# A change to a kernel

A Trainium2 kernel in Tile. Each change is traced through the code before it is run; then its result is given, and at the end why.

## The inputs

From the reference program:

~~~python
D_MODEL = 1024
BATCH = 1
SEQ = 1024
DEPTH = 2
DEC_BATCH = 8
DEC_SEQ = 8
PAST_LEN = 1024
PAGE_SIZE = 128
N_EVEN = (DEPTH + 1) // 2
N_ODD = DEPTH // 2
EPS = 1e-6
A_HEADS = 4
A_DK = 64
A_DV = 128
A_WIDTH = A_HEADS * A_DV
A_QK = A_HEADS * A_DK
A_GATE_RANK = 16
A_GATE_NORM = 16.0
A_CHUNK = 64
B_WIDTH = D_MODEL // 2
B_CONV = 31
EVEN_IN = 2 * A_QK + A_WIDTH + A_GATE_RANK + A_WIDTH + 2 * B_WIDTH
EVEN_OUT = A_WIDTH + B_WIDTH
C_PATTERNS = ((128, 1), (512, 4), (2048, 16))
C_GROUPS = len(C_PATTERNS)
C_HEADS = 4
C_DH = 64
C_QKV = 3 * C_GROUPS * C_HEADS * C_DH
C_WIDTH = C_HEADS * C_DH
C_QBLOCK = 128
D_GROUPS = 4
D_DH = 64
D_WIDTH = D_GROUPS * D_DH
D_CHUNK = 128
ODD_IN = C_QKV + 2 * D_WIDTH
ODD_OUT = C_WIDTH + D_WIDTH
N_BUCKETS = 32
MAX_DIST = 2048
D_FF = 2816
FFN_CONV = 3
kernel_name = "hybrid_gla_conformer_dilated_gmlp_step"
~~~

The reference program's inputs, by name, type and shape:

~~~text
x_prompt: float32 [1, 1024, 1024]
x_sample: float32 [8, 8, 1024]
state_gla: float32 [1, 8, 4, 64, 128]
state_conv_b: float32 [1, 8, 30, 512]
cache_c_w128: float32 [1, 8, 128, 2, 4, 64]
cache_c_w512: float32 [1, 8, 512, 2, 4, 64]
cache_c_w2048: float32 [1, 8, 1024, 2, 4, 64]
state_ffn_conv: float32 [2, 8, 2, 5632]
norm_pre_mix: float32 [2, 1024]
norm_post_mix: float32 [2, 1024]
norm_pre_ffn: float32 [2, 1024]
norm_post_ffn: float32 [2, 1024]
w_in_even: float32 [1, 1024, 2576]
w_gate2: float32 [1, 16, 256]
b_gate: float32 [1, 256]
gla_norm: float32 [1, 128]
conv_b_w: float32 [1, 31, 512]
conv_b_b: float32 [1, 512]
ln_b_g: float32 [1, 512]
ln_b_b: float32 [1, 512]
w_out_even: float32 [1, 1024, 1024]
w_in_odd: float32 [1, 1024, 2816]
rel_bias: float32 [32, 12]
sgu_ln_g: float32 [1, 256]
sgu_ln_b: float32 [1, 256]
sgu_w: float32 [1, 4, 128, 128]
sgu_b: float32 [1, 4, 128]
w_out_odd: float32 [1, 512, 1024]
w_up: float32 [2, 1024, 5632]
ffn_dw_w: float32 [2, 3, 5632]
ffn_dw_b: float32 [2, 5632]
w_down: float32 [2, 2816, 1024]
~~~

## The kernel

This version passes the check below. Parts that the changes do not touch are left out, as marked.

~~~python
import math
from contextlib import ExitStack
import numpy as np
import concourse.bass as bass
import concourse.tile as tile
from concourse import mybir
F32 = mybir.dt.float32
F32R = mybir.dt.float32r
I8 = mybir.dt.int8
AF = mybir.ActivationFunctionType
ALU = mybir.AluOpType
AX = mybir.AxisListType
PSUM = bass.MemoryType.PSUM
DRAM = bass.MemoryType.DRAM
P = 128
D = 1024
KT = D // P
SEQ = 1024
DB = 8
DS = 8
NS = DB * DS
# ... lines 22 to 56 left out
    for lv in range(7):
# ... lines 58 to 89 left out
    same, back = q == k, q - 4 == k
# ... lines 91 to 95 left out
class Half:
    def __init__(self, idx):
        self.i = idx
        self.t0 = 512 * idx
        self.ns = NS if idx else 0
        self.n = 512 + self.ns
        self.pieces = [(0, 288), (288, 288)] if idx else [(0, 512)]
        self.blocks = [(b * P, P) for b in range(4)] + ([(512, NS)] if idx else [])
class Kern:
    def __init__(self, ctx, tc, I, O):
        self.tc, self.nc, self.I, self.O = tc, tc.nc, I, O
        self.uid = 0
        pool = lambda name, **kw: ctx.enter_context(tc.tile_pool(name=name, **kw))
        self.cp = pool("cp", bufs=1)
        self.dp = pool("dp", bufs=1, space=DRAM)
        self.ar = [pool("arA", bufs=24), pool("arB", bufs=24)]
        self.wp = pool("wp", bufs=3)
        self.ap = pool("ap", bufs=10)
        self.fp = pool("fp", bufs=2)
        self.np_ = pool("np", bufs=1)
        self.mp = pool("mp", bufs=2)
        self.pg = pool("pg", bufs=4, space=PSUM)
        self.pn = pool("pn", bufs=1, space=PSUM)
# ... lines 119 to 124 stand in the diff
    def at(self, h, shape, dt=F32, name="a"):
        return self.ar[h.i].tile(shape, dt, tag="u", name=self.nm(name))
    def mt(self, shape, tag, dt=F32, bufs=None):
        return self.mp.tile(shape, dt, tag=tag, name=self.nm(tag), bufs=bufs)
    def wk(self, i, shape, dt=F32):
        return self.mp.tile(shape, dt, tag=f"w{i}", name=self.nm(f"w{i}"), bufs=1)
    def psm(self):
        return self.pm.tile([P, 512], F32, tag="m", name=self.nm("m"))
    def psn(self):
        return self.pn.tile([P, 512], F32, tag="n", name=self.nm("n"))
    def dram(self, shape, name):
        return self.dp.tile(shape, F32, tag=self.nm(name), name=self.nm(name))
    def dma(self, out, in_):
        self.nc.scalar.dma_start(out, in_)
# ... lines 139 to 142 left out
    def tt(self, out, a, b, op):
        self.nc.vector.tensor_tensor(out=out, in0=a, in1=b, op=op)
# ... lines 145 to 148 left out
    def gts(self, out, a, s1, s2, op0=ALU.mult, op1=ALU.add):
# ... lines 150 to 154 left out
    def copy(self, out, in_):
        self.rr += 1
        if self.rr % 2:
# ... lines 158 to 164 left out
        self.nc.tensor.matmul(out, l, r, start=start, stop=stop)
    def rstd(self, out, in_, scale):
# ... lines 167 to 172 stand in the diff
        self.dma(self.ident, I["c_id"])
        self.ones = cp.tile([P, P], F32, name="ones")
# ... lines 175 to 182 left out
        self.bm = cp.tile([NS, DB], F32, name="bm")
# ... lines 184 to 188 left out
        rows = self.at(self.halves[0], [P, P], name="rows")
        names = [("norm_pre_mix", 16), ("norm_post_mix", 16), ("norm_pre_ffn", 16), ("norm_post_ffn", 16),
# ... lines 191 to 193 left out
        for n, k in names:
            self.dma(rows[r0:r0 + k, :], I[n].rearrange("a (k p) -> (a k) p", p=P))
# ... lines 196 to 214 left out
        for l in range(2):
            dw = cp.tile([P, 4, 2 * NFF], F32, name=f"dw{l}")
            for q in range(2):
                rw = self.at(self.halves[0], [88, P], name="rw")
# ... lines 219 to 223 left out
                self.tr(ps[:, :88], rw)
# ... lines 225 to 229 left out
        self.fst = cp.tile([P, 2 * NFF, NS // 4], F32, name="fst")
# ... lines 231 to 234 left out
    def chunk(self, w, k0, nk, c0, m):
        raw = self.wp.tile([P, 8, P], F32, tag="raw", name=self.nm("raw"), bufs=2)
        whi = self.wp.tile([P, 8, P], F32R, tag="whi", name=self.nm("whi"))
        wlo = self.wp.tile([P, 8, P], F32R, tag="wlo", name=self.nm("wlo"))
        self.wdma(raw[:, :nk, :m], w[k0 * P:(k0 + nk) * P, c0:c0 + m].rearrange("(k p) m -> p k m", p=P))
        self.gts(whi[:, :nk, :m], raw[:, :nk, :m], 1.0, 0.0)
        self.tt(wlo[:, :nk, :m], raw[:, :nk, :m], whi[:, :nk, :m].bitcast(F32), ALU.subtract)
        return whi, wlo
    def gemm(self, h, hs, w, k0, c0, m):
        nk = len(hs)
        whi, wlo = self.chunk(w, k0, nk, c0, m)
        ps = [self.pg.tile([P, 512], F32, tag="g", name=self.nm("g")) for _ in h.pieces]
        for k in range(nk):
            for j, (wt, e) in enumerate(((whi, 0), (whi, 1), (wlo, 0))):
# ... lines 249 to 254 stand in the diff
            hi = self.at(h, [P, h.n], F32R, "hi")
            lo = self.at(h, [P, h.n], F32R, "lo")
        else:
            hi = tag_pool.tile([P, h.n], F32R, tag="act", name=self.nm("hi"))
            lo = tag_pool.tile([P, h.n], F32R, tag="act", name=self.nm("lo"))
        self.acopy(hi, src)
        self.tt(lo, src, hi.bitcast(F32), ALU.subtract)
        return hi, lo
    def sq_add(self, h, ss, src, k):
        if k == 0:
            self.act(ss, src, AF.Square)
            return
        sq = self.np_.tile([P, h.n], F32, tag="sq", name=self.nm("sq"), bufs=1)
        self.act(sq, src, AF.Square)
        self.nc.gpsimd.tensor_tensor(out=ss, in0=ss, in1=sq, op=ALU.add)
    def new_ss(self, h):
        return self.np_.tile([P, h.n], F32, tag="ss", name=self.nm("ss"), bufs=1)
    def rb(self, h, ss):
        nb = len(h.blocks)
        ps = self.psn()
        for b, (c0, sz) in enumerate(h.blocks):
            self.mm(ps[:sz, b:b + 1], ss[:, c0:c0 + sz], self.ones[:, :1], True, True)
        r = self.np_.tile([P, 8], F32, tag="r", name=self.nm("r"), bufs=1)
        self.rstd(r[:, :4], ps[:, :4], 1.0 / D)
        if h.ns:
            self.rstd(r[:NS, 4:5], ps[:NS, 4:5], 1.0 / D)
        rb = self.np_.tile([P, h.n], F32, tag="rb", name=self.nm("rb"), bufs=1)
        for part in ([0, 1, 2, 3], [4]):
            if part[0] >= nb:
                continue
            pb = self.psn()
            for b in part:
                c0, sz = h.blocks[b]
                dg = self.np_.tile([P, P], F32, tag="dg", name=self.nm("dg"), bufs=2)
                self.ts(dg[:sz, :sz], self.ident[:sz, :sz], r[:sz, b:b + 1], 0.0, ALU.mult, ALU.add)
# ... lines 290 to 295 left out
    def pre_norm(self, h, xt, ss, name, l):
        rb = self.rb(h, ss)
        out = []
        for k in range(KT):
            self.stt(xt[k], xt[k], self.v(name, l * KT + k), rb, ALU.mult, ALU.mult)
            out.append(self.split(h, xt[k]))
        return out
    def post_norm(self, h, y, ss, xs, name, l, xnew):
        rb = self.rb(h, ss)
        ss2 = None
        for k in range(KT):
            xl = self.np_.tile([P, h.n], F32, tag="xl", name=self.nm("xl"), bufs=1)
            self.dma(xl, xs[k])
            self.stt(y[k], y[k], self.v(name, l * KT + k), rb, ALU.mult, ALU.mult)
            self.tt(y[k], y[k], xl, ALU.add)
            if xnew is not None:
                if ss2 is None:
                    ss2 = self.new_ss(h)
                self.sq_add(h, ss2, y[k], k)
                self.dma(xnew[k], y[k])
        return ss2
    def load_x(self, h, xs):
        I = self.I
        xp = I["x_prompt"][0]
        xt = [self.at(h, [P, h.n], name="x") for _ in range(KT)]
        for part in range(2):
# ... lines 322 to 326 left out
            if h.ns:
                xsb = self.at(h, [NS, 512], name="xsb")
                self.dma(xsb, I["x_sample"].rearrange("b s d -> (b s) d")[:, part * 512:part * 512 + 512])
                pss = self.psm()
            for kk in range(4):
# ... lines 332 to 335 left out
                self.copy(xt[k][:, :512], ps)
                if h.ns:
                    self.tr(pss[:, kk * NS:(kk + 1) * NS], xsb[:, kk * P:(kk + 1) * P])
# ... lines 339 to 341 left out
        ss = self.new_ss(h)
# ... lines 343 to 359 left out
    def out_proj(self, h, mo, w, wk0=0):
        hs = [self.split(h, t) for t in mo]
        y = []
        ss = self.new_ss(h)
        for m in range(KT):
            ps = self.gemm(h, hs, w, wk0, m * P, P)
            t = self.at(h, [P, h.n], name="y")
            for q, (p0, pw) in enumerate(h.pieces):
                self.acopy(t[:, p0:p0 + pw], ps[q][:, :pw])
            self.sq_add(h, ss, t, m)
            y.append(t)
        return y, ss
    def ffn_state(self, l):
        h = self.halves[1]
        src = self.I["state_ffn_conv"][l].rearrange("b r c -> (b r) c")
        for g in range(11):
            nt = 4
            rw = self.wk(3, [16, 512])
# ... lines 378 to 419 left out
    def ffn(self, h, hs, l):
        parts = [[0, 1, 2, 3], [4, 5, 6, 7], [8, 9, 10, 11], [12, 13, 14, 15], [16, 17, 18], [19, 20, 21]]
        acts = {}
        y = None
        for j in parts[0]:
            acts[j] = self.ffn_up(h, hs, l, j)
        ss = None
        for pi, part in enumerate(parts):
            nxt = parts[pi + 1] if pi + 1 < len(parts) else []
            if nxt:
                acts[nxt[0]] = self.ffn_up(h, hs, l, nxt[0])
            if y is None:
                y = [self.at(h, [P, h.n], name="y") for _ in range(KT)]
            if not nxt:
                ss = self.new_ss(h)
            for m in range(KT):
                ps = self.gemm(h, [acts[j] for j in part], self.I["w_down"][l], part[0], m * P, P)
                for q, (p0, pw) in enumerate(h.pieces):
                    dst = y[m][:, p0:p0 + pw]
                    if pi == 0:
                        self.acopy(dst, ps[q][:, :pw])
                    else:
                        self.tt(dst, dst, ps[q][:, :pw], ALU.add)
                if not nxt:
                    self.sq_add(h, ss, y[m], m)
            for j in nxt[1:]:
                acts[j] = self.ffn_up(h, hs, l, j)
        return y, ss
    def ffn_rows(self, l):
# ... lines 449 to 472 stand in the diff
            off = 30 if h.i else 0
# ... lines 474 to 482 stand in the diff
                if w1 < pw:
                    self.stt(usn[:, c, :], th[:, w1:pw], 1.0, ga[:, w1:pw], ALU.add, ALU.mult)
            if not h.i:
                nc.gpsimd.tensor_copy(self.uhalo[:, c, :], u[:, 482:512])
# ... lines 487 to 492 stand in the diff
                t = self.at(h, [m, h.n], name=nme)
                for q, (p0, pw) in enumerate(h.pieces):
                    self.acopy(t[:, p0:p0 + pw], ps[q][:m, :pw], sc)
# ... lines 496 to 502 stand in the diff
        st["us"] = [self.at(h, [P, DB, 38], name="us") for _ in range(4)]
        for c in range(4):
            self.nc.vector.tensor_copy(st["us"][c][:, :, 30:], st["usn"][:, c, :].rearrange("p (b s) -> p b s", s=8))
        for q in range(2):
            rw = self.wk(3, [P, 512])
            self.dma(rw[:120, :], src[q * 120:(q + 1) * 120, :])
            for c in range(4):
                ps = self.psm()
                self.tr(ps[:, :120], rw[:120, c * P:(c + 1) * P])
                self.copy(st["us"][c][:, 4 * q:4 * q + 4, :30], ps[:, :120].rearrange("p (b r) -> p b r", r=30))
        ps = self.psm()
        for c in range(4):
            self.tr(ps[:30, c * P:(c + 1) * P], st["u"][c][:, 512:542])
        ob = self.wk(3, [P, 512])
        self.copy(ob[:30, :], ps[:30, :])
        self.dma(O["p_conv_b"][0, 0], ob[:30, :])
        ps = self.psm()
        for c in range(4):
            self.tr(ps[:NS, c * P:(c + 1) * P], st["usn"][:, c, :])
        ob = self.wk(3, [P, 512])
        self.copy(ob[:NS, :], ps[:NS, :])
        for b in range(DB):
            self.dma(O["s_conv_b"][0, b, 22:30, :], ob[b * 8:(b + 1) * 8, :])
        self.dma(O["s_conv_b"][0, :, 0:22, :], I["state_conv_b"][0, :, 8:30, :])
    def conv(self, h, st):
        out = []
        for c in range(4):
            u = st["u"][c]
            t = self.at(h, [P, h.n], name="cv")
            tw = lambda k: self.cvw[:, c, k:k + 1]
            bias = self.v("conv_b_b", c)
            if not h.i:
# ... lines 535 to 540 stand in the diff
                self.ts(t[:, :512], u[:, 30:], tw(30), bias, ALU.mult, ALU.add)
                self.ts(tsv, us[:, :, 30:], tw(30), bias, ALU.mult, ALU.add)
# ... lines 543 to 548 stand in the diff
            for c in range(4):
# ... lines 550 to 555 stand in the diff
            z = self.wk(1, [P, 512])
            th = self.wk(2, [P, 512])
            for c in range(4):
                self.act(z[:, c * sz:(c + 1) * sz], pb[:, c * sz:(c + 1) * sz], AF.Identity,
                         scale=self.lnh[:, c:c + 1], bias=self.lnh[:, 4 + c:5 + c])
            self.act(th[:, :4 * sz], z[:, :4 * sz], AF.Tanh)
# ... lines 562 to 568 stand in the diff
        ag = self.mt([P, 2], "ag")
# ... lines 570 to 574 left out
    def gates(self, h, glr):
        out = []
        for hp in range(2):
            t = self.at(h, [P, h.n], name="ga")
            for q, (p0, pw) in enumerate(h.pieces):
                ps = self.psm()
                self.mm(ps[:, :pw], self.wg2[:, hp * P:(hp + 1) * P], glr[:, p0:p0 + pw], True, True)
# ... lines 582 to 584 left out
        for hp in range(2):
# ... lines 586 to 588 left out
        for hp in range(2):
# ... lines 590 to 594 left out
    def gla(self, h, st):
        nc = self.nc
# ... lines 597 to 602 stand in the diff
            self.dma(t, st["r"][c])
            for p0, pw in h.pieces:
                th = self.wk(2, [P, 512])
# ... lines 606 to 611 stand in the diff
                t = self.at(h, [P, h.n], name=n)
                self.dma(t, st[n][hp])
                dst.append(t)
        groups = [h.blocks[:2], h.blocks[2:4]] + ([h.blocks[4:]] if h.ns else [])
        AT = {}
        def pairs(lv):
            for gi, grp in enumerate(groups):
                sz = grp[0][1]
                if sz < P and lv > 2:
                    continue
                nb = len(grp)
                ps = [self.psm() for _ in range(2)]
                for bi, (c0, _) in enumerate(grp):
                    for hp in range(2):
                        for e in range(2):
                            rs = slice(64 * e, 64 * e + 64)
                            o = (2 * bi + hp) * sz
                            self.mm(ps[e][:sz, o:o + sz], k[hp][rs, c0:c0 + sz], q[hp][rs, c0:c0 + sz], True, True)
                for e in range(2):
                    if lv < 0:
                        AT[gi, e] = self.at(h, [P, 512], name="AT")
                    w = 2 * nb * sz
                    pv = ps[e][:sz, :w].rearrange("p (h t) -> p h t", t=sz)
                    av = AT[gi, e][:sz, :w].rearrange("p (h t) -> p h t", t=sz)
                    if lv < 0:
                        mk = self.ident[:sz, :sz].unsqueeze(1).to_broadcast([sz, 2 * nb, sz])
                        self.tt(av, pv, mk, ALU.mult)
# ... lines 639 to 650 stand in the diff
        tb = [self.at(h, [P, h.n], name="tot") for _ in range(2)]
# ... lines 652 to 658 stand in the diff
            for hp in range(2):
                qv = q[hp][:, :n].rearrange("p (n two b) -> p n two b", two=2, b=B)
                kv = k[hp][:, :n].rearrange("p (n two b) -> p n two b", two=2, b=B)
                tv = tot[hp][:, :n // B].rearrange("p (n two) -> p n two", two=2)
                self.tt(qv[:, :, 1, :], qv[:, :, 1, :], tv[:, :, 0].unsqueeze(2).to_broadcast([P, nb, B]), ALU.mult)
                self.tt(kv[:, :, 0, :], kv[:, :, 0, :], tv[:, :, 1].unsqueeze(2).to_broadcast([P, nb, B]), ALU.mult)
                nt = tb[hp][:, off:off + nb]
                self.tt(nt, tv[:, :, 0], tv[:, :, 1], ALU.mult)
                nxt.append(nt)
            tot = nxt
# ... lines 669 to 674 stand in the diff
                self.dma(vc[:, c, :sz], st["v"][c][:, c0:c0 + sz])
# ... lines 676 to 678 left out
            vt = self.wk(5, [P, 512])
            self.copy(vt[:sz, :], ps[:sz, :])
            ps = self.psm()
            for hp in range(2):
# ... lines 683 to 688 stand in the diff
                for hd in range(4):
                    r0, hp = 64 * (hd % 2), hd // 2
                    o = po[hd % 2][:, hp * P:(hp + 1) * P]
                    self.mm(o, atile(b, hd), vt[:, hd * P:(hd + 1) * P], True, S is None)
                    if S is not None:
# ... lines 694 to 700 left out
                for hp in range(2):
                    if S is None:
                        nc.vector.tensor_copy(Sn[:, hp, :], pk[:, hp * P:(hp + 1) * P])
                    else:
                        self.stt(Sn[:, hp, :], S[:, hp, :], tot[hp][:, b:b + 1], pk[:, hp * P:(hp + 1) * P],
                                 ALU.mult, ALU.add)
# ... lines 707 to 712 stand in the diff
                self.act(sq[:sz, hd * P:(hd + 1) * P], po[hd % 2][:sz, (hd // 2) * P:(hd // 2 + 1) * P], AF.Square,
                         accum_out=ss[:sz, hd:hd + 1])
            self.rstd(ss[:sz, :], ss[:sz, :], 1.0 / P)
            on = self.wk(3, [P, 512])
            for e in range(2):
# ... lines 718 to 733 stand in the diff
        for hp in range(2):
            for bg in range(2):
                t = self.at(h, [P, 4, P], name="S0")
                self.dma(t, I["state_gla"][0, 4 * bg:4 * bg + 4, 2 * hp:2 * hp + 2].rearrange("b h k v -> (h k) b v"))
                S0[hp, bg] = t
        qm = []
        for hd in range(4):
            r0, hp = 64 * (hd % 2), hd // 2
            t = self.at(h, [P, DB * NS], name="qm")
            nc.gpsimd.memset(t, 0.0)
            for b in range(DB):
                nc.vector.tensor_copy(t[r0:r0 + 64, b * NS + b * DS:b * NS + (b + 1) * DS],
                                      q[hp][r0:r0 + 64, c0 + b * DS:c0 + (b + 1) * DS])
            qm.append(t)
        for hd in range(4):
            r0, hp = 64 * (hd % 2), hd // 2
            o = po[hd % 2][:NS, hp * P:(hp + 1) * P]
            self.mm(o, atile(hd), vt[:NS, hd * P:(hd + 1) * P], True, False)
            for b in range(DB):
                self.mm(o, qm[hd][:, b * NS:(b + 1) * NS], S0[hp, b // 4][:, b % 4, :],
                        False, b == DB - 1)
        for hp in range(2):
            for bg in range(2):
                km = self.at(h, [NS, 4, P], name="km")
# ... lines 758 to 770 left out
        I = self.I
# ... lines 772 to 789 left out
    def sgu_consts(self, h):
        nc, I = self.nc, self.I
# ... lines 792 to 804 left out
        if h.ns:
# ... lines 806 to 808 left out
            for g in range(4):
                wb = self.wk(2, [NS, NS])
# ... lines 811 to 813 left out
                self.tt(wb, wb, smask, ALU.mult)
                ps = self.psm()
                self.tr(ps[:NS, :NS], wb)
                self.copy(wsb[:, g, :], ps[:NS, :NS])
# ... lines 818 to 825 left out
    def in_odd(self, h, hs):
        O = self.O
        w = self.I["w_in_odd"][0]
        st = {}
        zq = {}
        zk = {}
        zv = {}
# ... lines 833 to 839 stand in the diff
                    t = self.at(h, [P, h.n], name="qkv")
# ... lines 841 to 851 left out
                    if kind == 0:
                        zq[g, hp] = self.dram([P, h.n], "zq")
                        self.dma(zq[g, hp], t)
                        continue
# ... lines 856 to 868 left out
                    if tb:
# ... lines 870 to 876 stand in the diff
                            self.dma(zv[g, hp][:512].rearrange("(b p) c -> p b c", p=P), rows)
                        if blks:
                            dst = out[:, e, 2 * hp:2 * hp + 2, :].rearrange("(b p) h d -> p b (h d)", p=P)
                            self.dma(dst, rows[:, blks[0]:, :])
                    if h.ns:
                        pt = self.psm()
                        self.tr(pt[:NS, :P], t[:, 512:])
                        self.copy(srow[g][:, e, hp * P:(hp + 1) * P], pt[:NS, :P])
            if h.ns:
                name, n = (("s_kv128", 128), ("s_kv512", 512), ("s_kv2048", 1032))[g]
                for b in range(DB):
                    self.dma(O[name][0, b, n - 8:n].rearrange("s k h d -> s (k h d)"),
                             srow[g][8 * b:8 * b + 8].rearrange("p k c -> p (k c)"))
                st[f"vn{g}"] = self.dram([NS, 256], "vns")
                self.dma(st[f"vn{g}"], srow[g][:, 1, :])
        st["zq"], st["zk"], st["zv"] = zq, zk, zv
        for nme, c0 in (("du", 2304), ("dv", 2560)):
            st[nme] = []
            for e in range(2):
                ps = self.gemm(h, hs, w, 0, c0 + e * P, P)
                t = self.at(h, [P, h.n], name=nme)
                for q, (p0, pw) in enumerate(h.pieces):
                    self.act(t[:, p0:p0 + pw], ps[q][:, :pw], AF.Gelu_apprx_tanh)
                st[nme].append(t)
# ... lines 901 to 906 stand in the diff
                self.tr(ps[:sz, e * P:(e + 1) * P], st["dv"][e][:, c0:c0 + sz])
            vn = self.mt([P, 256], "kt", bufs=1)
            self.layer_norm(vn[:sz, :], ps[:sz, :256])
            self.tt(vn[:sz, :], vn[:sz, :], sgl[:sz, 0, :], ALU.mult)
# ... lines 911 to 916 stand in the diff
                self.mm(pm[64 * (g % 2):64 * (g % 2) + 64, (g // 2) * P:(g // 2) * P + sz],
                        vn[:sz, 64 * g:64 * g + 64], wt, True, True)
            for e in range(2):
                src = pm[:, e * P:e * P + sz]
                tmp = self.wk(2, [P, P])
                if sz == P:
                    self.tt(tmp, src, sgb[:, e, :], ALU.add)
                else:
                    self.tt(tmp[:, :sz].rearrange("p (b s) -> p b s", s=DS), src.rearrange("p (b s) -> p b s", s=DS),
# ... lines 926 to 932 stand in the diff
        sk = self.skew
# ... lines 934 to 942 left out
    def attention(self, h, st, prev):
# ... lines 944 to 949 left out
        nk = 2 if h.i else 1
        oc = []
        for hp in range(2):
# ... lines 953 to 968 left out
            for e in range(2):
                bias = self.bias_tile(h, 2 * hp + e)
                rs = slice(64 * e, 64 * e + 64)
                for x in range(4):
# ... lines 973 to 990 left out
                    for j in range(4):
                        for i, kk in enumerate(srcs):
# ... lines 993 to 998 stand in the diff
                    c0 = P if (x == 0 and not h.i) else 0
                    self.act(s[:, c0:256], s[:, c0:256], AF.Exp, bias=nmx[:, 0, e, x:x + 1],
# ... lines 1001 to 1007 stand in the diff
            self.dma(v0, st["zv"][0, hp][:512].rearrange("(b p) c -> p b c", p=P))
# ... lines 1009 to 1013 left out
            for e in range(2):
                for x in range(4):
# ... lines 1016 to 1021 left out
                    pts = self.wk(2 + (e * 4 + x) % 2, [P, 256])
                    self.copy(pts[:, first * P:], pt[:, first * P:256])
                    for i in range(first, 2):
# ... lines 1025 to 1027 left out
                            v = v0[:, x - 1, 64 * e:64 * e + 64]
                        else:
# ... lines 1030 to 1035 stand in the diff
                t = self.at(h, [P, 4, P], name="v1")
                self.dma(t, src["zv"][1, hp][:512].rearrange("(p r) c -> p r c", r=4))
                v1.append(t)
            v2 = []
            for j in range(4):
                t = self.at(h, [32 * nk, 4, P], name="v2")
# ... lines 1042 to 1046 left out
            for e in range(2):
                cs = slice(64 * e, 64 * e + 64)
                for x in range(4):
# ... lines 1050 to 1052 left out
                    for i in range(nk):
                        self.tr(pt[:, i * P:(i + 1) * P], s[:, 256 + i * P:256 + (i + 1) * P])
                    self.tr(pt[:g2w, 256:384], s[:, 256 + g1w:])
                    pts = self.wk(2 + (e * 4 + x) % 2, [P, 384])
                    self.copy(pts[:, :g1w], pt[:, :g1w])
                    self.copy(pts[:g2w, 256:384], pt[:g2w, 256:384])
                    for i in range(nk):
                        self.mm(po[cs, x * P:(x + 1) * P], v1[i][:, x, cs], pts[:, i * P:(i + 1) * P], i == 0, False)
# ... lines 1061 to 1071 stand in the diff
    def combine(self, stat, sela, selb):
        nc = self.nc
        xm = self.mt([P, 2, 4, 4, 4], "xm", bufs=1)
        for lay, mask in ((0, self.rm), (1, self.km)):
            src = stat[:, lay].rearrange("p s h b -> p b (s h)").unsqueeze(2).to_broadcast([P, 4, 4, 4])
            msk = mask.unsqueeze(1).unsqueeze(3).to_broadcast([P, 4, 4, 4])
            for b in range(4):
                self.tt(xm[:, lay, b], src[:, b], msk[:, b], ALU.mult)
# ... lines 1080 to 1084 left out
        oth = self.mt([P, 2, 2, 2, 4], "oth", bufs=1)
# ... lines 1086 to 1090 left out
        dd = self.mt([P, 2, 2, 8], "dd", bufs=1)
        mx = self.mt([P, 2, 8], "mx", bufs=1)
        own_m, oth_m = f(stat[:, :, 0]), f(oth[:, :, 0])
        self.tt(mx, own_m, oth_m, ALU.max)
        self.tt(dd[:, 0], own_m, mx, ALU.subtract)
# ... lines 1096 to 1105 left out
        nc, I = self.nc, self.I
# ... lines 1107 to 1142 left out
    def cache_pairs(self, h, b, e):
        I = self.I
        c1 = I["cache_c_w512"][0, b, :, e].rearrange("(m r) h d -> m r (h d)", r=4)
        c2 = I["cache_c_w2048"][0, b, :, e].rearrange("(m r) h d -> m r (h d)", r=16)
        for z in range(4):
# ... lines 1148 to 1154 left out
            yield z, 2, t
        t = self.at(h, [P, 2, 256], name="kc")
        self.dma(t[:, 0, :], I["cache_c_w128"][0, b, :, e].rearrange("m h d -> m (h d)"))
        yield 4, 1, t
    def sample_attention(self, h, st):
        nc = self.nc
        qs = self.at(h, [P, 6, NS], name="qs")
        kn = self.at(h, [P, 6, NS], name="kn")
        vn = [self.at(h, [NS, 2, 256], name="vn") for _ in range(2)]
        qb = []
        for g in range(3):
# ... lines 1166 to 1171 left out
            for hp in range(2):
                for e in range(2):
                    rs = slice(64 * e, 64 * e + 64)
                    c0 = (2 * hp + e) * 8
                    nc.vector.tensor_copy(t[rs, hp, :, c0:c0 + 8],
# ... lines 1177 to 1182 stand in the diff
            for bl in range(4):
                b = 4 * stk + bl
                rows = slice(32 * bl, 32 * bl + 32)
                ps = None
                for z, n, kc in self.cache_pairs(h, b, 0):
# ... lines 1188 to 1195 left out
                    for hp in range(2):
                        self.mm(ps[rows, :n * P], qb[g][:, hp, b, :], kT[:, :n, hp, :], hp == 0, hp == 1)
                    bank, c0 = z // 2, 256 * (z % 2)
                    w = n * P
                    if z == 4:
                        for g2 in range(3):
                            for hp in range(2):
                                self.mm(ps[rows, P + NS * g2:P + NS * g2 + NS], qb[g2][:, hp, b, :],
                                        kn[:, 2 * g2 + hp, :], hp == 0, hp == 1)
# ... lines 1205 to 1210 stand in the diff
            nc.vector.reduce_max(out=mx[:, 3:4], in_=mx[:, :3], axis=AX.X)
            self.ts(mx[:, 3:4], mx[:, 3:4], -1.0, 0.0, ALU.mult, ALU.add)
            sm = self.mt([P, 4], "ssm", bufs=1)
# ... lines 1214 to 1218 left out
            for i in range(3):
                self.ts(S[i], S[i], sm[:, 3:4], 0.0, ALU.mult, ALU.add)
# ... lines 1221 to 1226 left out
                else:
                    self.tr(pt[:, :P], S[i][:, :P])
                    for g in range(3):
                        self.tr(pt[:NS, (1 + g) * P:(2 + g) * P], S[i][:, P + NS * g:P + NS * g + NS])
# ... lines 1231 to 1236 stand in the diff
                for hp in range(2):
                    o = po[:, (hp * DB + b) * 16:(hp * DB + b) * 16 + 16]
# ... lines 1239 to 1244 left out
                            c = c - 512 * (z // 2) if z < 4 else 0
                            self.mm(o, vc[:, i, cs], t[:, c + qc:c + qc + 16], z == 0 and i == 0, False)
# ... lines 1247 to 1259 stand in the diff
            self.gdma(O["s_kv128"][0, b, :120], I["cache_c_w128"][0, b, 8:])
            self.gdma(O["s_kv512"][0, b, :504], I["cache_c_w512"][0, b, 8:])
            for q in range(4):
                self.gdma(O["s_kv2048"][0, b, 256 * q:256 * q + 256], I["cache_c_w2048"][0, b, 256 * q:256 * q + 256])
    def run(self):
        I, O = self.I, self.O
        A, B = self.halves
        self.consts()
        self.S = None
# ... lines 1269 to 1318 stand in the diff
        self.store_y(B, y)
# ... lines 1320 to 1322 left out
def kernel(**inputs):
    import concourse.bacc as bacc
    from concourse.bass_utils import run_bass_kernel_spmd
    nc = bacc.Bacc("TRN2", target_bir_lowering=False, num_devices=1)
    arrays, I, O = {}, {}, {}
# ... lines 1328 to 1331 left out
        I[name] = nc.dram_tensor(f"in_{name}", a.shape, mybir.dt.from_np(a.dtype), kind="ExternalInput").ap()
# ... lines 1333 to 1337 left out
    return tuple(r.results[0][f"out_{name}"] for name, _ in OUT_SHAPES)
~~~

## The check

Each version is built for the chip and then run in the instruction-level simulator with its race detector on. The run must end, and the outputs must be finite and agree with the reference within bounds. A version can fail by a data race, a semaphore race, a deadlock, NaN or inf, wrong values, a read of memory that it has not written, or a refusal by the build. The simulator fills memory that was never written with NaN and refuses most reads of bytes that still belong to an earlier tile. Tile gives a tile its slot at its first write; tiles of one tag take their slots in the order in which the code first writes them, while other ready work may be reordered; a deadlock over slots is found when the kernel is built. The race detector takes semaphore waits and drains, with what follows from them, as order. Queue order serves between TensorE's matmuls and transposes, except in the row-tile case below; on another engine it does not order a compute instruction's write after an earlier compute instruction's read, whatever the distance. It also counts as data races, when nothing orders them, two engines on one PSUM bank and 32-partition quadrant, reads included; two matmuls from different row tiles of one tiling mode into one bank and quadrant; and two Pool instructions in which different Q7 cores both read or both write the same 16 partitions, the cores being counted from each operand's start partition. A wait on an engine's compute instruction covers its earlier compute instructions. Most reads of SBUF or PSUM bytes last written under another tensor's name are refused, padding included.

## Change 1, to the kernel above

~~~diff
--- before.py
+++ after.py
@@ -119,6 +119,7 @@
         self.pm = pool("pm", bufs=3, space=PSUM)
         self.halves = [Half(0), Half(1)]
         self.rr = 0
+        self.bg = None
     def nm(self, s):
         self.uid += 1
         return f"{s}_{self.uid}"
@@ -167,6 +168,26 @@
         p, n = out.shape
         self.ts(out, in_, scale, EPS, ALU.mult, ALU.add)
         self.nc.gpsimd.tensor_tensor(out=out, in0=out, in1=self.mhalf[:p, :n], op=ALU.pow)
+    def during(self, gen, steps, products):
+        self.drain()
+        self.bg, self.rate, self.acc, self.cnt, self.want = gen, steps / products, 0.0, 0, steps
+    def pump(self, units):
+        if self.bg is None:
+            return
+        self.acc += units * self.rate
+        while self.acc >= 1.0 and self.bg is not None:
+            self.acc -= 1.0
+            self.cnt += 1
+            if next(self.bg, self) is self:
+                print("done early", self.cnt, self.want)
+                self.bg = None
+    def drain(self):
+        if self.bg is not None:
+            k = self.cnt
+            for _ in self.bg:
+                self.cnt += 1
+            print("drained", k, self.cnt, self.want)
+            self.bg = None
     def consts(self):
         nc, I, cp = self.nc, self.I, self.cp
         self.ident = cp.tile([P, P], F32, name="ident")
@@ -249,6 +270,7 @@
                 for q, (p0, pw) in enumerate(h.pieces):
                     self.mm(ps[q][:m, :pw], wt[:, k, :m], hs[k][e][:, p0:p0 + pw],
                             k == 0 and j == 0, k == nk - 1 and j == 2)
+        self.pump(nk / 8 * h.n / 512)
         return ps
     def split(self, h, src, tag_pool=None):
         if tag_pool is None:
@@ -449,24 +471,24 @@
         dst = self.O["p_ffn_conv"][l, 0].rearrange("r (k p) -> (r k) p", p=P)
         ps = self.psm()
         self.tr(ps[:88, :P], self.lastp.rearrange("p r k -> p (r k)"))
-        rw = self.wk(5, [P, P])
+        rw = self.fp.tile([P, P], F32, tag="c", name=self.nm("rw"), bufs=3)
         self.copy(rw[:88, :], ps[:88, :P])
         self.dma(dst, rw[:88, :])
         for b in range(DB):
             ps = self.psm()
             self.tr(ps[:88, :P], self.lasts[:, b].rearrange("p r k -> p (r k)"))
-            rw = self.wk(5, [P, P])
+            rw = self.fp.tile([P, P], F32, tag="c", name=self.nm("rw"), bufs=3)
             self.copy(rw[:88, :], ps[:88, :P])
             self.dma(self.O["s_ffn_conv"][l, b].rearrange("r (k p) -> (r k) p", p=P), rw[:88, :])
-    def in_even(self, h, hs):
+    def in_even(self, h, hs, st, names):
         nc = self.nc
         w = self.I["w_in_even"][0]
-        st = {}
-        st["u"] = []
-        if h.ns:
-            usn = self.at(h, [P, 4, NS], name="usn")
-            st["usn"] = usn
-        for c in range(4):
+        if "u" in names:
+            st["u"] = []
+            if h.ns:
+                usn = self.at(h, [P, 4, NS], name="usn")
+                st["usn"] = usn
+        for c in range(4 if "u" in names else 0):
             pa = self.gemm(h, hs, w, 0, 1552 + c * P, P)
             pb = self.gemm(h, hs, w, 0, 2064 + c * P, P)
             u = self.at(h, [P, 30 + 512 if h.i else 512], name="u")
@@ -474,9 +496,9 @@
             if h.i:
                 nc.gpsimd.tensor_copy(u[:, :30], self.uhalo[:, c, :])
             for q, (p0, pw) in enumerate(h.pieces):
-                th = self.wk(2, [P, 512])
+                th = self.fp.tile([P, 512], F32, tag="c", name=self.nm("th"), bufs=3)
                 self.act(th[:, :pw], pb[q][:, :pw], AF.Tanh, scale=0.5)
-                ga = self.wk(1, [P, 512])
+                ga = self.fp.tile([P, 512], F32, tag="c", name=self.nm("ga"), bufs=3)
                 self.acopy(ga[:, :pw], pa[q][:, :pw], 0.5)
                 w1 = min(pw, 512 - p0)
                 self.stt(u[:, off + p0:off + p0 + w1], th[:, :w1], 1.0, ga[:, :w1], ALU.add, ALU.mult)
@@ -487,6 +509,8 @@
             st["u"].append(u)
         for nme, c0, cnt, m, sc in (("glr", 1024, 1, 16, 1.0), ("q", 0, 2, P, 0.125), ("k", 256, 2, P, 1.0),
                                     ("v", 512, 4, P, 1.0), ("r", 1040, 4, P, 0.5)):
+            if nme not in names:
+                continue
             st[nme] = []
             for c in range(cnt):
                 ps = self.gemm(h, hs, w, 0, c0 + c * P, m)
@@ -496,7 +520,6 @@
                 z = self.dram([m, h.n], "z" + nme)
                 self.dma(z, t)
                 st[nme].append(z)
-        return st
     def conv_state(self, h, st):
         I, O = self.I, self.O
         src = I["state_conv_b"][0].rearrange("b r c -> (b r) c")
@@ -535,6 +558,8 @@
                 self.ts(t, u, tw(30), bias, ALU.mult, ALU.add)
                 for s in range(1, 31):
                     self.stt(t[:, s:], u[:, :512 - s], tw(30 - s), t[:, s:], ALU.mult, ALU.add)
+                    if s % 5 == 0:
+                        yield
             else:
                 us = st["us"][c]
                 tsv = t[:, 512:].rearrange("p (b s) -> p b s", s=8)
@@ -543,6 +568,8 @@
                 for k in range(30):
                     self.stt(t[:, :512], u[:, k:k + 512], tw(k), t[:, :512], ALU.mult, ALU.add)
                     self.stt(tsv, us[:, :, k:k + 8], tw(k), tsv, ALU.mult, ALU.add)
+                    if k % 5 == 4:
+                        yield
             out.append(t)
         for b, (c0, sz) in enumerate(h.blocks):
             ps = self.psm()
@@ -550,6 +577,7 @@
                 self.tr(ps[:sz, c * P:(c + 1) * P], out[c][:, c0:c0 + sz])
             tk = self.wk(3, [P, 512])
             self.layer_norm(tk[:sz, :], ps[:sz, :])
+            yield
             pb = self.psm()
             for c in range(4):
                 self.tr(pb[:, c * sz:(c + 1) * sz], tk[:sz, c * P:(c + 1) * P])
@@ -562,7 +590,8 @@
             for c in range(4):
                 self.stt(out[c][:, c0:c0 + sz], th[:, c * sz:(c + 1) * sz], 1.0, z[:, c * sz:(c + 1) * sz],
                          ALU.add, ALU.mult)
-        return out
+            yield
+        st["cv"] = out
     def layer_norm(self, out, src):
         p = src.shape[0]
         s6 = self.mt([P, 6], "s6")
@@ -597,6 +626,7 @@
         glr = self.at(h, [16, h.n], name="glr")
         self.dma(glr, st["glr"][0])
         a = self.gates(h, glr)
+        yield
         sr = []
         for c in range(4):
             t = self.at(h, [P, h.n], name="sr")
@@ -606,6 +636,7 @@
                 self.act(th[:, :pw], t[:, p0:p0 + pw], AF.Tanh)
                 self.stt(t[:, p0:p0 + pw], th[:, :pw], 1.0, t[:, p0:p0 + pw], ALU.add, ALU.mult)
             sr.append(t)
+            yield
         q, k = [], []
         for dst, n in ((q, "q"), (k, "k")):
             for hp in range(2):
@@ -639,12 +670,13 @@
                     else:
                         mk = self.lev[:sz, lv, :sz].unsqueeze(1).to_broadcast([sz, 2 * nb, sz])
                         nc.vector.copy_predicated(av, mk, pv)
+                yield
         def atile(b, hd):
             gi, bi = b // 2, b % 2
             sz = h.blocks[b][1]
             o = (2 * bi + hd // 2) * sz
             return AT[gi, hd % 2][:sz, o:o + sz]
-        pairs(-1)
+        yield from pairs(-1)
         for hp in range(2):
             self.tt(q[hp], q[hp], a[hp], ALU.mult)
         tot = list(a)
@@ -652,7 +684,7 @@
         off = 0
         for lv in range(7):
             B = 1 << lv
-            pairs(lv)
+            yield from pairs(lv)
             n = h.n if lv < 3 else 512
             nb = n // (2 * B)
             nxt = []
@@ -669,6 +701,7 @@
             if lv == 2:
                 tot3 = nxt
             off += nb
+            yield
         for b, (c0, sz) in enumerate(h.blocks):
             vc = self.wk(4, [P, 4, P])
             for c in range(4):
@@ -683,6 +716,7 @@
                 self.tr(ps[:sz, hp * P:(hp + 1) * P], k[hp][:, c0:c0 + sz])
             kt = self.mt([P, 256], "kt", bufs=1)
             self.copy(kt[:sz, :], ps[:sz, :256])
+            yield
             po = [self.psm() for _ in range(2)]
             if sz == P:
                 S = self.S
@@ -707,6 +741,7 @@
                 self.S = Sn
             else:
                 self.gla_sample(h, po, lambda hd: atile(b, hd), vt, kt, q, tot3, c0)
+            yield
             ss = self.mt([P, 4], "oss")
             sq = self.wk(1, [P, 512])
             for hd in range(4):
@@ -718,16 +753,18 @@
                 self.tt(on[:sz, :].rearrange("p (h e t) -> p e h t", h=2, e=2)[:, e],
                         po[e][:sz, :256].rearrange("p (h t) -> p h t", h=2),
                         ss[:sz, e:4:2].unsqueeze(2).to_broadcast([sz, 2, P]), ALU.mult)
+            yield
             pt = self.psm()
             for hd in range(4):
                 self.tr(pt[:, hd * sz:(hd + 1) * sz], on[:sz, hd * P:(hd + 1) * P])
             for hd in range(4):
                 self.stt(sr[hd][:, c0:c0 + sz], pt[:, hd * sz:(hd + 1) * sz], self.v("gla_norm"),
                          sr[hd][:, c0:c0 + sz], ALU.mult, ALU.mult)
+            yield
         if h.i:
             for hp in range(2):
                 self.dma(self.O["p_gla"][0, 0, 2 * hp:2 * hp + 2].rearrange("h k v -> (h k) v"), self.S[:, hp, :])
-        return sr
+        st["gl"] = sr
     def gla_sample(self, h, po, atile, vt, kt, q, tot3, c0):
         nc, I, O = self.nc, self.I, self.O
         S0 = {}
@@ -833,7 +870,7 @@
         srow = [None] * 3
         for g in range(3):
             if h.ns:
-                srow[g] = self.wk(4, [NS, 2, 256])
+                srow[g] = self.fp.tile([NS, 2, 256], F32, tag="u", name=self.nm("srow"), bufs=2)
             for hp in range(2):
                 for kind in range(3):
                     ps = self.gemm(h, hs, w, 0, kind * 768 + g * 256 + hp * P, P)
@@ -870,7 +907,7 @@
                         pt = self.psm()
                         for b in tb:
                             self.tr(pt[:, b * P:(b + 1) * P], t[:, b * P:(b + 1) * P])
-                        rows = self.wk(1 + (self.rr // 2) % 3, [P, 4, P])
+                        rows = self.fp.tile([P, 4, P], F32, tag="c", name=self.nm("rows"), bufs=3)
                         self.copy(rows[:, tb[0]:, :].rearrange("p b c -> p (b c)"), pt[:, tb[0] * P:])
                         if e:
                             zv[g, hp] = self.dram([h.n, P], "zv")
@@ -901,6 +938,7 @@
         return st
     def gmlp(self, h, st):
         wst, wsb, sgl, sgb = self.sgu_consts(h)
+        yield
         for b, (c0, sz) in enumerate(h.blocks):
             ps = self.psm()
             for e in range(2):
@@ -911,6 +949,7 @@
             self.tt(vn[:sz, :], vn[:sz, :], sgl[:sz, 1, :], ALU.add)
             if sz < P:
                 self.dma(self.O["s_sgu_v"][0].rearrange("b s c -> (b s) c"), vn[:sz, :])
+            yield
             pm = self.psm()
             for g in range(4):
                 wt = wst[:, g, :] if sz == P else wsb[:, g, :]
@@ -926,7 +965,7 @@
                             sgb[:, e, :DS].unsqueeze(1).to_broadcast([P, DB, DS]), ALU.add)
                 u = st["du"][e][:, c0:c0 + sz]
                 self.tt(u, u, tmp[:, :sz], ALU.mult)
-        return st["du"]
+            yield
     def bias_tile(self, h, hd):
         g1w, g2w = (256, 64) if h.i else (128, 32)
         t = self.at(h, [P, 256 + g1w + g2w], name="bias")
@@ -993,6 +1032,7 @@
                             self.mm(ps[32 * j:32 * j + 32, g1w + 32 * i:g1w + 32 * i + 32],
                                     qt[2][rs, x * P + 32 * j:x * P + 32 * j + 32], kk[2][rs, 4 * j + x:512:16], True, True)
                     self.add_max(s[:, 256:], ps[:, :g1w + g2w], bias[:, 256:], stat[:, 1, 0, e, x:x + 1])
+                    yield
                 self.ts(nmx[:, :, e, :], stat[:, :, 0, e, :], -1.0, 0.0, ALU.mult, ALU.add)
                 for x in range(4):
                     s = S[e, x]
@@ -1001,7 +1041,9 @@
                              accum_out=stat[:, 0, 1, e, x:x + 1])
                     self.act(s[:, 256:], s[:, 256:], AF.Exp, bias=nmx[:, 1, e, x:x + 1],
                              accum_out=stat[:, 1, 1, e, x:x + 1])
+                yield
             wt = self.combine(stat, sela[0], selb[0])
+            yield
             o = self.at(h, [P, h.n], name="oc")
             oc.append(o)
             v0 = self.at(h, [P, 4, P], name="v0")
@@ -1030,6 +1072,7 @@
                             v = vp0[:, 64 * e:64 * e + 64]
                         self.mm(po[64 * e:64 * e + 64, x * P:(x + 1) * P], v, pts[:, i * P:(i + 1) * P],
                                 i == first, i == 1)
+                    yield
             self.copy(o[:, :512], po)
             v1 = []
             for src in ([prev] if h.i else []) + [st]:
@@ -1061,11 +1104,12 @@
                     for j in range(4):
                         self.mm(po[cs, x * P + 32 * j:x * P + 32 * j + 32], v2[j][:, x, cs],
                                 pts[:g2w, 256 + 32 * j:256 + 32 * j + 32], False, j == 3)
+                    yield
             ov = o[:, :512].rearrange("p (i j r) -> p r j i", j=4, r=4)
             pv = po.rearrange("p (r j i) -> p r j i", r=4, j=4)
             for r in range(4):
                 self.tt(ov[:, r], ov[:, r], pv[:, r], ALU.add)
-        return oc
+        st["oc"] = oc
     def add_max(self, out, a, b, mx):
         self.nc.vector.tensor_tensor_reduce(out=out, in0=a, in1=b, scale=1.0, scalar=-3.0e38, op0=ALU.add,
                                             op1=ALU.max, accum_out=mx)
@@ -1177,6 +1221,7 @@
                                           qs[rs, 2 * g + hp, :].rearrange("p (b s) -> p b s", s=DS))
             qb.append(t)
         masks = self.sample_masks(h)
+        yield
         po = self.psm()
         for stk in range(2):
             S = [self.at(h, [P, w], name="S") for w in (512, 512, 320)]
@@ -1205,6 +1250,7 @@
                         w = 320
                     mk = masks[bank] if bank < 2 else masks[2 + stk]
                     self.tt(S[bank][rows, c0:c0 + w], ps[rows, :w], mk[rows, c0:c0 + w], ALU.add)
+                    yield
             mx = self.mt([P, 4], "smx", bufs=1)
             for i in range(3):
                 nc.vector.reduce_max(out=mx[:, i:i + 1], in_=S[i], axis=AX.X)
@@ -1231,6 +1277,7 @@
                     self.copy(t[:, :P], pt[:, :P])
                     self.copy(t[:NS, P:], pt[:NS, P:])
                 PT.append(t)
+                yield
             for bl in range(4):
                 b = 4 * stk + bl
                 vcs = list(self.cache_pairs(h, b, 1))
@@ -1247,13 +1294,14 @@
                     for g in range(3):
                         self.mm(o, vn[g // 2][:, g % 2, cs], PT[2][:NS, (1 + g) * P + qc:(1 + g) * P + qc + 16],
                                 False, g == 2)
+                yield
         ocs = self.mt([P, 2, NS], "ocs", bufs=1)
         for hp in range(2):
             for e in range(2):
                 rs = slice(64 * e, 64 * e + 64)
                 src = po[rs, hp * P:(hp + 1) * P].rearrange("p (b x) -> p b x", x=16)[:, :, 8 * e:8 * e + 8]
                 nc.vector.tensor_copy(ocs[rs, hp, :].rearrange("p (b s) -> p b s", s=DS), src)
-        return ocs
+        st["ocs"] = ocs
     def cache_rows(self):
         I, O = self.I, self.O
         for b in range(DB):
@@ -1269,50 +1317,62 @@
         xs = {(s, h.i): [self.dram([P, h.n], f"x{s}") for _ in range(KT)] for s in range(4) for h in self.halves}
         def mixed_x(h, y, ss, s, name, l, last=False):
             return self.post_norm(h, y, ss, xs[s, h.i], name, l, None if last else xs[s + 1, h.i])
-        st = {}
+        def close(h, mo, w, l, s):
+            y, ss = self.out_proj(h, mo, w)
+            ss = mixed_x(h, y, ss, s, "norm_post_mix", l)
+            return self.pre_norm(h, y, ss, "norm_pre_ffn", l)
+        st, hs = ({}, {}), {}
         for h in (A, B):
             xt, ss = self.load_x(h, xs[0, h.i])
-            hs = self.pre_norm(h, xt, ss, "norm_pre_mix", 0)
-            st[h.i] = self.in_even(h, hs)
+            hs[h.i] = self.pre_norm(h, xt, ss, "norm_pre_mix", 0)
+            if not h.i:
+                self.in_even(A, hs[0], st[0], ("u",))
+                self.during(self.conv(A, st[0]), 32, 20)
+                self.in_even(A, hs[0], st[0], ("glr", "q", "k", "v", "r"))
+        self.in_even(B, hs[1], st[1], ("u",))
+        self.during(self.gla(A, st[0]), 48, 13)
+        self.in_even(B, hs[1], st[1], ("glr", "q", "k", "v", "r"))
+        self.drain()
         self.ffn_state(0)
-        def mix0(h):
-            if h.i:
-                self.conv_state(h, st[1])
-            c = self.conv(h, st[h.i])
-            o = self.gla(h, st[h.i])
-            return o + c
-        def close(h, mo, w, l, name, s):
-            y, ss = self.out_proj(h, mo, w)
-            ss = mixed_x(h, y, ss, s, name, l)
-            return self.pre_norm(h, y, ss, "norm_pre_ffn", l)
-        hs = close(A, mix0(A), I["w_out_even"][0], 0, "norm_post_mix", 0)
-        y, ss = self.ffn(A, hs, 0)
+        hA = close(A, st[0]["gl"] + st[0]["cv"], I["w_out_even"][0], 0, 0)
+        def mix0():
+            self.conv_state(B, st[1])
+            yield from self.conv(B, st[1])
+            yield from self.gla(B, st[1])
+        self.during(mix0(), 100, 60)
+        y, ss = self.ffn(A, hA, 0)
+        self.drain()
+        self.cache_rows()
         ss = mixed_x(A, y, ss, 1, "norm_post_ffn", 0)
         hA = self.pre_norm(A, y, ss, "norm_pre_mix", 1)
-        self.cache_rows()
-        hs = close(B, mix0(B), I["w_out_even"][0], 0, "norm_post_mix", 0)
+        hB = close(B, st[1]["gl"] + st[1]["cv"], I["w_out_even"][0], 0, 0)
         self.odd_consts()
         so = {0: self.in_odd(A, hA)}
-        y, ss = self.ffn(B, hs, 0)
+        def mix1(h):
+            yield from self.gmlp(h, so[h.i])
+            if h.ns:
+                yield from self.sample_attention(h, so[1])
+            yield from self.attention(h, so[h.i], so[0])
+            oc = so[h.i]["oc"]
+            if h.ns:
+                for hp in range(2):
+                    self.nc.vector.tensor_copy(oc[hp][:, 512:], so[1]["ocs"][:, hp, :])
+            so[h.i]["mo"] = oc + so[h.i]["du"]
+        self.during(mix1(A), 50, 68)
+        y, ss = self.ffn(B, hB, 0)
+        self.drain()
         self.ffn_rows(0)
+        hA = close(A, so[0]["mo"], I["w_out_odd"][0], 1, 2)
         ssB = mixed_x(B, y, ss, 1, "norm_post_ffn", 0)
         hB = self.pre_norm(B, y, ssB, "norm_pre_mix", 1)
-        def mix1(h):
-            od = self.gmlp(h, so[h.i])
-            if h.ns:
-                ocs = self.sample_attention(h, so[1])
-            oc = self.attention(h, so[h.i], so[0])
-            if h.ns:
-                for hp in range(2):
-                    self.nc.vector.tensor_copy(oc[hp][:, 512:], ocs[:, hp, :])
-            return oc + od
-        hA = close(A, mix1(A), I["w_out_odd"][0], 1, "norm_post_mix", 2)
         so[1] = self.in_odd(B, hB)
         self.ffn_state(1)
+        self.during(mix1(B), 120, 60)
         y, ss = self.ffn(A, hA, 1)
+        self.drain()
         mixed_x(A, y, ss, 3, "norm_post_ffn", 1, last=True)
         self.store_y(A, y)
-        hB = close(B, mix1(B), I["w_out_odd"][0], 1, "norm_post_mix", 2)
+        hB = close(B, so[1]["mo"], I["w_out_odd"][0], 1, 2)
         y, ss = self.ffn(B, hB, 1)
         self.ffn_rows(1)
         mixed_x(B, y, ss, 3, "norm_post_ffn", 1, last=True)
~~~

### Trace

**Step 1. The hunks.**
- `__init__`: adds `self.bg = None`.
- `during`/`pump`/`drain`: a Python generator is advanced from inside code emission. No memory is touched.
- `gemm`: calls `pump(nk / 8 * h.n / 512)` after its matmuls.
- `ffn_rows`, `in_even`, `in_odd`: scratch moves from `wk` slots of `mp` to pool `fp`, tag "c" (bufs=3) and tag "u" (bufs=2).
- `in_even`: takes `st` and `names`, so it can be emitted in two parts.
- `conv`, `gla`, `gmlp`, `attention`, `sample_attention`: become generators, with results put in `st["cv"]`, `st["gl"]`, `st["oc"]`, `st["ocs"]`.
- `run`: reorders emission. Mixers are pumped under `in_even` and `ffn`, and `close(A, …, 1, 2)` moves ahead of `mixed_x(B, y, ss, 1, …)`.

**Step 2. Do the generator mechanics work?**
`next(self.bg, self) is self` detects exhaustion, since every bare yield gives None. The generators call no `gemm`, so `pump` does not re-enter. `yield from pairs(lv)` runs the nested body. `gl` and `cv` are read by `close(A, …)` after `self.drain()`, and `mo` likewise after its drain. No name is read before it is set.

**Step 3. Trip counts of the first two backgrounds.**
conv(A) yields 4·6 + 4·2 = 32 times. Rate is 32/20 = 1.6, and the 13 products of A's second `in_even` give 20.8 steps. It stops inside the taps of c=3, where no PSUM tile is held. B's eight "u" products add 8·1.125·1.6 = 14.4, total 35.2, so conv ends there; `during` would drain it otherwise.
gla(A) yields 1 + 4 + 2 + 21 + 16 = 44 times. The 13 products at 1.125·48/13 give 54, so it also finishes. Both orders are legal dataflow.

**Step 4. Arena slots (24 per half).**
Under conv(A): `hs[0]` holds 16; u and cv together hold at most 5, since u[c] is dead once cv[c] is complete; transients fit in the 3 left.
gla(A) in arA: cv 4, sr 4, q 2, k 2, a 2, AT 4, tb 2 = 20, while B's `hs[1]` 16, usn 1 and u 4 stand in arB, 21 plus transients.
mix0 is in arB while ffn(A) holds 16 + 8 = 24 in arA. mix1(A) runs in arA against ffn(B) in arB, and mix1(B) is the mirror image. Background and foreground use different halves in all ffn phases. No arena overflow is found; some temporaries of `gates` and `attention` are in lines left out.

**Step 5. PSUM slots across yields.**
`pm` has 3 buffers. gla keeps `po` (two) across yields, then takes one `pt`. `pairs` takes two and consumes both before its yield. The visible foreground of gla(A), `in_even`, takes only `pg`. `ffn_up` is left out, so its use of `pm` is not established.

**Step 6. Scratch across yields.**
conv holds `tk = self.wk(3, …)` across its new yield. The foreground `in_even` no longer uses `wk`: th and ga come from `fp` tag "c", three buffers, with two in use per piece. In `in_odd`, `srow[g]` is finished at the end of its g trip, so two "u" slots serve three trips. The new scratch tiles are written before they are read by the same lines as earlier.

**Step 7. The single-buffer norm pool under the new order.**
`np_` tiles are `bufs=1`: `new_ss` has tag "ss", and `rb` uses "r" and "rb". `psn` has tag "n" in a pool of `bufs=1`. Question: does any ss stay live while another ss is first written?

- load_x → pre_norm: `rb` reads it immediately. Closed.
- ffn(A, hA, 0): ss, drain, `cache_rows`, then `mixed_x(A, y, ss, …)`. The drained mix0 contains no `new_ss`. Closed.
- close: out_proj's ss goes straight to post_norm, whose `rb` precedes its `ss2`. Closed.
- ffn(B, hB, 0): the new order is

`y, ss = self.ffn(B, hB, 0)` / `self.drain()` / `self.ffn_rows(0)` / `hA = close(A, so[0]["mo"], …)` / `ssB = mixed_x(B, y, ss, 1, …)`.

Here ss(B) has been written by `sq_add`, and its last reader is `rb(B)` inside `mixed_x(B)`. Before that, `close(A)` calls `out_proj`, which makes ss(A) and first-writes it with `self.act(ss, src, AF.Square)` at m=0. The one "ss" slot is still B's.

**Step 8. Can the scheduler escape by running rb(B) early?**
Other ready work may be reordered, so ss(A) waiting on rb(B) is not by itself a cycle. Follow what rb(B) needs:
- `rb(B)` begins with `ps = self.psn()` and `self.mm(ps[:sz, b:b + 1], ss[:, …], self.ones[:, :1], True, True)`. That matmul is the first write of a tag "n" tile.
- Tag "n" tiles are first written in code order. `rb` inside close(A)'s post_norm is earlier in the code, so its "n" tile comes before that of `rb(B)`.
- That earlier matmul reads ss(A) as its stationary operand.
- ss(A) cannot get its slot until ss(B) is released.
- ss(B) is released only after rb(B)'s matmuls.

The cycle: ss(A) first write → release of ss(B) → rb(B) matmul into "n" → earlier "n" tile of rb(A) → ss(A). None of these can move. It is a slot deadlock independent of timing, found at build.

The same would hold through tags "r" and "rb", each with one buffer and first-written in code order. In the removed order, `ssB = mixed_x(B, y, ss, 1, …)` and `pre_norm` both stood before `close(A, mix1(A), …)`, so every ss was read before the next was made.

**Step 9. Remaining places.**
After that, `ssB` is read at once by `pre_norm(B)`. ffn(A, hA, 1) is followed by drain and `mixed_x(A)`, with no ss in mix1(B). Final close(B) and ffn(B, hB, 1) are in sequence, and `ffn_rows(1)` makes no ss. The ss overlap occurs once only. `cache_rows` only moves in emission order; its DRAM regions are those it had.

**Step 10. Weighing.**
The interleaving itself shows no fault in the printed lines, and hidden `ffn_up` scratch stays open. The reordering around `close(A, so[0]["mo"], …)` keeps ss(B) live over a new ss in a one-slot tag, and the one-slot "n" tag fixes the order that would be needed to free it. The forecast is that scheduling stops with a deadlock over slots when the kernel is built, ahead of any simulated result.

Verdict before the run: it deadlocks (chance of passing: 4 in 100).

### Result

The version deadlocked.

~~~text
DeadlockException: Deadlock detected!
Tile xl_2821_15585 (needed by I-15586, InstDMACopy from kernel.py::139) is waiting for a slot of tag 'xl' of pool 'np' (bufs=1); all of that tag's slots are held by xl_2819_15578.
Tile w1_3162_17514 (needed by I-17515, InstDMACopy from kernel.py::139) is waiting for a slot of tag 'w1' of pool 'mp' (bufs=1); all of that tag's slots are held by w1_3150_17485.
Tile w2_3156_17496 (needed by I-17497, InstDMACopy from kernel.py::139) is waiting for a slot of tag 'w2' of pool 'mp' (bufs=1); all of that tag's slots are held by w2_3154_17490.
Tile w3_3126_17374 (needed by I-17375, InstDMACopy from kernel.py::139) is waiting for a slot of tag 'w3' of pool 'mp' (bufs=1); all of that tag's slots are held by w3_3124_17366.
Tile ss_2763_15364 (needed by I-15386, InstActivation from kernel.py::155) is waiting for a slot of tag 'ss' of pool 'np' (bufs=1); all of that tag's slots are held by ss_2661_14920.
Tile sq_2780_15432 (needed by I-15433, InstActivation from kernel.py::155) is waiting for a slot of tag 'sq' of pool 'np' (bufs=1); all of that tag's slots are held by sq_2774_15408.
Tile whi_2943_16073 (needed by I-16076, InstTensorScalarPtr from kernel.py::151) is waiting for a slot of tag 'whi' of pool 'wp' (bufs=3); all of that tag's slots are held by whi_2913_15871, whi_2921_15932, whi_2932_16001.
Tile raw_2961_16202 (needed by I-16205, InstDMACopy from kernel.py::141) is waiting for a slot of tag 'raw' of pool 'wp' (bufs=2); all of that tag's slots are held by raw_2942_16072, raw_2950_16133.
If the tiles on a line above must be live at the same time, raise bufs= for their tag or give some of them another tag.
  line 1395, in kernel: with tile.TileContext(nc) as tc:
~~~

## Trying a fix

Steps 7 and 8 found this. ss_2763 is the sum of close(A)'s out_proj; ss_2661, holding the only slot, is that of ffn(B, hB, 0). The stalled xl, sq and weight tiles fit as followers. Norming B first frees the slot without adding buffers.

~~~diff
--- before.py
+++ after.py
@@ -1363,7 +1363,7 @@
         self.drain()
         self.ffn_rows(0)
-        hA = close(A, so[0]["mo"], I["w_out_odd"][0], 1, 2)
         ssB = mixed_x(B, y, ss, 1, "norm_post_ffn", 0)
         hB = self.pre_norm(B, y, ssB, "norm_pre_mix", 1)
+        hA = close(A, so[0]["mo"], I["w_out_odd"][0], 1, 2)
         so[1] = self.in_odd(B, hB)
         self.ffn_state(1)
~~~

Both sums of B are now read by their rb before out_proj of A first writes its own, so each one-slot tag is used in turn. No space is added: B's 8 y tiles and 16 splits fill arB's 24 slots, while close(A) works in arA. The pumping stays. What remains open is a fault hidden behind the deadlock, in mix1(B) under ffn(A, hA, 1), where left-out lines decide. Chance of passing: 82 in 100.

The patched version passed the check.

The pass confirms that B's sum held the one "ss" slot and that reading it before `close(A)` breaks the cycle; the patched version was not run on a chip. It cures the fault for the check and gives up only the placement of A's closing products ahead of B's two norms. The pumping stays. The forecast left mix1(B) open on left-out lines; the check found no fault there.

## Why change 1 failed

The rule is the check's: tiles of one tag are first written in code order, and the code gives "ss" one slot. Early work on B's sum was barred because its reader needs a later "n" tile; the order of first writes bars it whatever the number of "n" slots. Before the change, `ssB = mixed_x(B, …)` and `pre_norm` stood ahead of `close(A, mix1(A), …)`, so each sum was read before the next was written.

On a chip. The build stops while the instructions are being ordered, so no program exists and nothing reaches a chip.

The trace in hindsight. Steps 7 and 8 decided it. The message confirms the "ss" pair; it does not list "n", so that edge rests on the code and the slot rule.

Step 7 is false in "`np_` tiles are `bufs=1`": `dg` is an `np_` tile with `bufs=2`. The cycle does not pass through `dg`. Step 8 is false in "The same would hold through tags "r" and "rb"": in the printed lines `rb` reads `ss` only in its first matmuls, before it writes either tile, so freeing B's sum needs neither tag.

Steps 4 and 5 left `gates`, `attention` and `ffn_up` open because of left-out lines. The patched version keeps the interleaving, and only moves `close(A, …)` behind B's two norms, so its pass settles those for the check. The run showed no second fault.

To carry over. When phases are reordered, list each value passed from one phase to a later one and check whether a phase now placed between them first-writes another tile of the same tag with too few slots. Then check whether the reader that would free the slot must wait for the tile that lacks it, for instance because the reader first-writes a tile of another tag whose earlier tile in code order depends on that waiting tile. First writes of one tag keep code order whatever its number of slots.
